# A change to a kernel

A Trainium2 kernel in raw Bass. Each change is traced through the code before it is run; then its result is given, and at the end why.

## The inputs

From the reference program:

~~~python
D_MODEL = 1024
BATCH = 1
SEQ = 256
DEPTH = 1
CHUNK = 64
GM_GROUPS = 8
GM_GROUP_DIM = D_MODEL // GM_GROUPS
GM_WIDTH = GM_GROUPS * GM_GROUP_DIM
GM_BLOCK = 128
DN_HEADS = 8
DN_DK = 128
DN_DV = 128
DN_KEY = DN_HEADS * DN_DK
DN_VAL = DN_HEADS * DN_DV
DN_CONV = 4
MOE_GROUPS = 4
MOE_EXPERTS_PER_GROUP = 8
N_EXPERTS = MOE_GROUPS * MOE_EXPERTS_PER_GROUP
MOE_TOPK = 2
D_EXPERT = D_MODEL // 2
MOE_BLOCK = 128
LN_EPS = 1e-5
RMS_EPS = 1e-6
L2_EPS = 1e-6
DEEPNORM_ALPHA = (2 * DEPTH) ** 0.25
DEEPNORM_BETA = (8 * DEPTH) ** -0.25
IN_SIZES = (2 * GM_WIDTH, 2 * DN_KEY + DN_VAL, DN_VAL, DN_HEADS, DN_HEADS, D_MODEL, D_MODEL)
IN_WIDTH = 2 * GM_WIDTH + 2 * DN_KEY + 2 * DN_VAL + 2 * DN_HEADS + 2 * D_MODEL
DEPTH_2 = 2
EPS = 1e-6
BLOCK = 128
MLA_HEADS = 8
MLA_Q_LORA = 256
MLA_KV_LORA = 128
MLA_NOPE = 64
MLA_ROPE = 32
MLA_V = 64
ROPE_BASE = 10000.0
DIL_HEADS = 8
DIL_HEAD_DIM = 64
DIL_PATTERNS = ((128, 1), (512, 4), (2048, 16))
SWA_Q_HEADS = 16
def setup_inputs(seed=0):
    out = dict(first_inputs(seed))
    for name, value in second_inputs(seed + 1).items():
        if name != "x":
            out[name + "_2"] = value
    return out
def setup_inputs(seed=0):
    import zlib
    import numpy as np
    out = dict(_drawn_inputs(seed))
    spreads = {}
    factors = {'b_in': 8.0,
     'gm_ln_g': 8.0,
     'gm_ln_b': 8.0,
     'gm_b_s': 6.979,
     'dn_norm_w': 8.0,
     'b_rg': 8.0,
     'b_re': 8.0,
     'e_q_norm_2': 7.219,
     'e_kv_norm_2': 4.369,
     'ffn_norm_2': 2.984,
     'o_sinks_2': 3.844}
    for name, (base, spread) in spreads.items():
        noise = np.random.default_rng([zlib.crc32(name.encode()), seed]).standard_normal(out[name].shape)
        drawn = base * np.exp(spread * noise) if base else spread * noise
        out[name] = __import__('jax').numpy.asarray(drawn.astype(out[name].dtype))
    for name, factor in factors.items():
        out[name] = (out[name] * factor).astype(out[name].dtype)
    return out
~~~

## The kernel

This version passes the check below. Parts that the changes do not touch are left out, as marked.

~~~python
from contextlib import ExitStack
import numpy as np
import concourse.bass as bass
from concourse import mybir
F32 = mybir.dt.float32
F16 = mybir.dt.float16
I32 = mybir.dt.int32
U32 = mybir.dt.uint32
F32R = mybir.dt.float32r
ALU = mybir.AluOpType
ACT = mybir.ActivationFunctionType
AX = mybir.AxisListType
P = 128
T = 256
NB = T // P
D = 1024
KD = D // P
# ... lines 18 to 36 left out
LORA = 448
D_FF = 2816
FF_BLOCKS = D_FF // P
MLA_Q, MLA_KV, NOPE, ROPE, VDIM = 256, 128, 64, 32, 64
# ... lines 41 to 47 stand in the diff
MIXER_SLOTS = 4
SLOT = 4096
PAGES = 13
PAGE = KD * T
BANK = 512
# ... lines 53 to 65 left out
CONVS = (("dn_k", 3, 8), ("dn_q", 2, 0), ("dn_v", 4, 16))
N_ROUTER = KD * 36 + ASSIGN + 64 + P
SPAN = P + T
# ... lines 69 to 81 left out
    mult = sum(((dist >= 0) & (dist <= w) & (dist % r == 0)).astype(int) for w, r in ((128, 1), (512, 4), (2048, 16)))
# ... lines 83 to 104 left out
    before = len(items)
# ... lines 106 to 112 left out
def build(nc, io, out, phases=3):
# ... lines 114 to 116 left out
    with ExitStack() as ctx:
# ... lines 118 to 127 left out
        def S(name):
            name = shared(name)[0]
            if name not in sems:
                sems[name] = ctx.enter_context(nc.semaphore(name))
            return sems[name]
        def V(name, n):
            return S(name), shared(name)[1] + n
# ... lines 135 to 146 left out
        psum = ctx.enter_context(nc.psum_tensor("psum", [P, 8, BANK], F32))
# ... lines 148 to 153 left out
        def page(n, count=1):
            return pages[:, n * PAGE:(n + count) * PAGE]
        def fm(n):
            return page(n).rearrange("p (k t) -> p k t", t=T)
        def tm(n):
            return page(n).rearrange("p (b d) -> p b d", b=NB)
# ... lines 160 to 187 left out
        ident, ones = table("identity"), table("ones")
        full = [S(f"bank{b}_full") for b in range(8)]
        free = [S(f"bank{b}_free") for b in range(8)]
# ... lines 191 to 194 left out
        uses = [0] * 8
        place = {}
        released = {}
        def bank_of(name, use=0):
            return psum[:, place[name][0], :]
        def await_full(eng, name):
            b, n = place[name]
            eng.wait_ge(full[b], n)
            return psum[:, b, :]
        def evacuated(name):
            return free[place[name][0]], place[name][1]
        def empty(ins, name):
            ins.then_inc(free[place[name][0]], 1)
        probs = page(6, 2)[:, 0:6 * SPAN].rearrange("p (n h s) -> p n h s", n=3, h=2)
        probs_t = page(6, 2)[:, 6 * SPAN:10 * SPAN].rearrange("p (n h s) -> p n h s", n=2, h=2)
        stats = page(6, 2)[:, 10 * SPAN:10 * SPAN + 3 * 12].rearrange("p (n w h b) -> p n w h b", n=3, w=3, h=2)
# ... lines 211 to 213 left out
        x_part = {"hi": part("x_hi", 9 * PAGE, PAGE).rearrange("p (k t) -> p k t", t=T),
                  "lo": part("x_lo", PAGE, PAGE).rearrange("p (k t) -> p k t", t=T)}
        gu_size, down_size = 2 * KD * P, KD * P
        gu_part = {"hi": [part(f"gu_hi{b}", 5 * PAGE - 2 * b * gu_size, gu_size) for b in range(2)],
# ... lines 218 to 223 stand in the diff
        PARTS = (("hi", "hi"), ("hi", "lo"), ("lo", "hi"))
        def ring_part(name, start, size):
            return nc.alloc_sbuf_tensor_at(name, [P, size], F32R, offset=ring_at + 4 * start)[:]
# ... lines 227 to 242 left out
        page_part = {n: part(f"in{n}", n * PAGE, PAGE).rearrange("p (k t) -> p k t", t=T) for n in (1, 2, 3, 4, 8, 9)}
# ... lines 244 to 252 left out
        rstd, part_mean = tiny[:, 32:34], tiny[:, 34:36]
# ... lines 254 to 265 left out
        class LayerSteps:
            def __init__(self, layer, it=None):
                self.layer, self.it = layer, it
            def at(self, n, each):
                return n if self.it is None else self.it * each + n
            def landed(self, eng, n):
                eng.wait_ge(landed[slot_no(n)], self.at(16 * nth_landing(n), 16))
            def bank(self, eng, sem, base, j, extra):
                eng.wait_ge(sem[j % 3], self.at(base[j % 3] + j // 3 + extra, 2))
            def step(self, eng, name, j):
                eng.wait_ge(S(name), self.at(self.layer * FF_BLOCKS + j + 1, 6))
# ... lines 277 to 280 left out
            def do(self, ins, name=None):
                if name is None:
                    self.n += 1
                    ins.then_inc(self.sem, 1)
                    self.last = (self.sem, self.n)
                elif name in place:
                    empty(ins, name)
                    self.last = (free[place[name][0]], place[name][1])
                else:
                    own = shared(name)[0]
                    self.counts[own] = self.counts.get(own, 0) + 1
                    ins.then_inc(S(name), 1)
                    self.last = (S(name), self.counts[own])
            def settle(self):
                self.eng.wait_ge(*self.last)
        PROJ_BANKS = (0, 1, 2, 3)
        block = ctx.enter_context(nc.Block())
        @block.tensor
        def _(pe):
            turn = [0]
            def take(name, bank=None):
                if bank is None:
                    bank = PROJ_BANKS[turn[0] % len(PROJ_BANKS)]
                    turn[0] += 1
                if uses[bank]:
                    pe.wait_ge(free[bank], uses[bank])
                uses[bank] += 1
                place[name] = (bank, uses[bank])
                return psum[:, bank, :]
            def give(ins, name):
                ins.then_inc(full[place[name][0]], 1)
# ... lines 312 to 317 left out
            def mm(o, lhsT, rhs, start, stop):
                return pe.matmul(o, lhsT, rhs, start=start, stop=stop, skip_group_check=True)
# ... lines 320 to 322 left out
            def split_unit(name, item, pair, high, x, halves=(0, 1), bank=None, ready=None):
# ... lines 324 to 328 left out
                for half in halves:
                    for k in range(KD):
                        if ready and half == 0 and k % 2 == 0:
                            pe.wait_ge(*ready(k // 2))
# ... lines 333 to 346 left out
            def tokens_half(part, i, item, c, high, x, ready=None, width=HALF, blocks=(0, 1), banks=(None, None)):
# ... lines 348 to 355 left out
                for b in blocks:
                    o = take(names[b], banks[b]) if c == 0 else bank_of(names[b])
                    for k4 in range(KD // 2):
                        k = c * KD // 2 + k4
                        if ready and i + b == 0 and k % 2 == 0:
                            pe.wait_ge(*ready(k // 2))
# ... lines 362 to 390 left out
            def transposes(name, srcs, bank=None):
                o = take(name, bank)
                for j, s in enumerate(srcs):
                    last = pe.transpose(o[:, j * P:(j + 1) * P], s, ident)
                give(last, name)
            def idle_products(count, bank):
                if uses[bank]:
                    pe.wait_ge(free[bank], uses[bank])
                for _ in range(count):
                    mm(psum[:, bank, :], ident, tables[:, 0:BANK], True, True)
            def spread(nm, src):
# ... lines 402 to 407 stand in the diff
                    return free[b], n
                return ready
            def split_ready(no):
                return lambda i: (S("h_split"), 4 * no + i + 1)
# ... lines 412 to 434 left out
            for g2 in range(KD // 2):
                o = take(f"spatial{g2}")
                for half in range(2):
                    g = 2 * g2 + half
                    for b in range(NB):
                        dst = o[:, half * T + b * P:half * T + (b + 1) * P]
# ... lines 441 to 548 left out
            for c in range(last_chunk + 1):
# ... lines 550 to 567 left out
                for hh in range(2):
                    o = take(f"o{c}_{hh}")
                    pe.wait_ge(*V("vnew_ready", 2 * c + hh + 1))
                    for j in range(4):
                        hd = 4 * hh + j
                        dst = o[r, j * P:(j + 1) * P]
# ... lines 574 to 592 left out
            for b in range(NB):
                for k in range(KD):
                    if b == 0 and k % 2 == 0:
                        pe.wait_ge(*spread_done("ln1")(k // 2))
# ... lines 597 to 664 left out
            base = list(uses)
# ... lines 666 to 676 left out
            def expert_pair(it, j):
                for r in range(2):
                    pe.wait_ge(free[r], it * ROUND + (j + base[r]))
                    pe.wait_ge(*V("xe_ready", it * (2 * ROUND) + (2 * j + r + 1)))
                    expert_h(r, landed_weights(6 * j + 2 * r, it), 0).then_inc(S("w1_read"), 1)
                    expert_h(r, landed_weights(6 * j + 2 * r + 1, it), 1).then_inc(full[r], 1)
                for r in range(2):
                    pe.wait_ge(free[2 + r], it * (2 * ROUND) + (2 * j + base[2 + r]))
                    scatter(r).then_inc(S("scattered"), 1)
                for r in range(2):
                    pe.wait_ge(free[r], it * ROUND + (j + base[r] + 1))
                    expert_t(r).then_inc(full[2 + r], 1)
                    pe.wait_ge(free[2 + r], it * (2 * ROUND) + (2 * j + base[2 + r] + 1))
                    expert_y(r, landed_weights(6 * j + 4 + r, it)).then_inc(full[2 + r], 1)
# ... lines 691 to 702 left out
            for r in range(2):
                pe.wait_ge(free[2 + r], uses[2 + r])
# ... lines 705 to 707 left out
            with pe.If(most > CAP):
                for c in range(1, MAX_PASSES):
                    pe.wait_ge(*V("more_act", c))
                    slot_products(psum[:, 1, :]).then_inc(S("more_t"), 1)
# ... lines 712 to 726 left out
            for n in range(4):
                pe.sem_inc(full[4 + n], 1)
            if phases < 3:
                return
            pe.wait_ge(free[0], uses[0])
            for n in range(8):
                mm(psum[:, 0, 0:P], ident, ones, True, True)
            def attend(heads, fill, scores_need, values_need):
# ... lines 735 to 746 left out
                for i in range(len(heads) + 2):
# ... lines 748 to 750 left out
                    if i >= 2:
# ... lines 752 to 757 left out
                        for part_, b in enumerate((0, 0, 1)):
                            for h2 in range(2):
                                dst = o[VDIM * h2:VDIM * h2 + VDIM, 0:P] if part_ == 0 else o[VDIM * h2:VDIM * h2 + VDIM, P:T]
# ... lines 761 to 763 left out
                    if 1 <= i <= len(heads):
                        j = i - 1
                        sec, n, _, _ = heads[j]
                        pe.wait_ge(*V(f"{sec}_probs", n + 1))
                        for h2 in range(2):
                            transposes(f"{sec}t{n}_{h2}", [probs[:, j % 3, h2, c * P:(c + 1) * P] for c in range(3)], 4 + h2)
# ... lines 770 to 788 stand in the diff
                    last.then_inc(full[j % 3], 1)
                def down(j, steps):
                    steps.step(pe, "hidden_split", j)
                    steps.step(pe, "down_split", j)
                    end = j == FF_BLOCKS - 1
                    for b in range(4):
                        if j == 0 and uses[4 + b]:
                            pe.wait_ge(free[4 + b], uses[4 + b])
                    for b in range(4):
                        for n, (wp, xp) in enumerate(PARTS):
                            last = mm(psum[:, 4 + b, :], hidden_part[xp][:, j % 3, b % NB * P:(b % NB + 1) * P],
                                      down_part[wp][j % 2][:, b // NB * HALF:(b // NB + 1) * HALF],
                                      j == 0 and n == 0, end and n == 2)
                        if end:
# ... lines 803 to 809 stand in the diff
                    for j in range(2, 8):
                        gate_up(j, LayerSteps(layer, it))
                        down(j - 1, LayerSteps(layer, it))
                for j in range(20, FF_BLOCKS):
                    gate_up(j, LayerSteps(layer))
# ... lines 815 to 874 left out
            def early_fill(i):
# ... lines 876 to 883 left out
                else:
                    tokens_half("e_out", 0, ("e_out", 0), 0, page_high[11], y, split_ready(3), blocks=(i % 2,), banks=(2, 3))
            attend(heads, early_fill, {4: ("qkB_ready", 1), 6: ("qkB_ready", 2)},
# ... lines 887 to 894 stand in the diff
            split_chunk(("o_kv", 0), 0, page_high[5], ("vS",))
            w = {"hi": page_high[5].rearrange("p (k c) -> p k c", c=T), "lo": chunk_of(slot_low[slot_no(item_no[("o_kv", 0)])], 0)}
            o = take("kS")
            for k in range(KD):
                if k % 2 == 0:
                    pe.wait_ge(*spread_done("att1")(k // 2))
# ... lines 901 to 909 left out
            give(last, "vS")
            release(("o_kv", 0), "vS")
            split_unit("qS0", ("o_in", 0), 0, page_high[6], x)
            qS, kS = fm(2), page(11)[:, 0:T]
# ... lines 914 to 920 stand in the diff
                elif i < 3:
                    split_unit("qS2", ("o_in", 1), 0, page_high[4], x, (i - 1,), 3)
                elif i < 5:
                    split_unit("qS3", ("o_in", 1), 1, page_high[3], x, (i - 3,), 2)
                elif i >= 8:
                    tokens_half("o_out", 0, ("o_out", 0), 0, page_high[4], y, split_ready(4), blocks=(i - 8,), banks=(2, 3))
            pe.wait_ge(*V("kvS_ready", 2))
# ... lines 928 to 935 stand in the diff
            st = Steps(act_e, "act_step")
            tables_at = [None]
            def use_tables(name):
                if tables_at[0] != name:
                    tables_at[0] = name
                    if name == "ln_exp":
                        act_e.preload_act_table_set("natural_log_exp_and_others")
                    else:
                        act_e.preload_act_table(name)
# ... lines 945 to 950 left out
            def layer_rstd(no):
                use_tables("ln_exp")
                act_e.wait_ge(*V("layer_stats", no + 1))
# ... lines 954 to 957 left out
            def split_high(count):
                while highs[0] < count:
                    item, c, high, _, size = split_pairs[highs[0]]
# ... lines 961 to 968 left out
                    act_e.activation(high[:, 0:size], slot(n)[:, c * size:(c + 1) * size], ACT.Copy).then_inc(S("w_high"), 1)
# ... lines 970 to 973 left out
            def input_high(dst, src, ready, splits={}, blocks=range(4)):
                for i in blocks:
                    if i in splits:
                        split_high(splits[i])
                    act_e.wait_ge(*ready(i))
                    act_e.activation(dst[:, 2 * i:2 * i + 2, :], src[:, 2 * i:2 * i + 2, :], ACT.Copy).then_inc(S("h_high"), 1)
            def evacuate(part, npairs, dst, func, bias, first=0):
                for n in range(npairs):
                    v = await_full(act_e, f"{part}{n}")
                    k = first + 2 * n
# ... lines 984 to 991 stand in the diff
                    else:
                        for k in (2 * i, 2 * i + 1):
                            act(dst[:, k, :], v[:, k % 2 * T:(k % 2 + 1) * T], ACT.Identity, "spread_high" if k % 2 else None,
                                scale=col(gain, k))
            use_tables("ln_exp")
# ... lines 997 to 1038 left out
            def inverse_norm(part, pg):
# ... lines 1040 to 1042 left out
                for q4 in range(4):
                    act_e.wait_ge(*evacuated(f"{part}_ss{q4}"))
                    dst = page(pg)[:, q4 * BANK:(q4 + 1) * BANK]
                    shift = {"bias": col("qscale")} if part == "q" else {}
                    act(dst, dst, ACT.Exp, f"{part}_inv", scale=-0.5, **shift)
            def silu_block(at):
                act_e.wait_ge(*V("conv_done", at + 1))
                dst = fm(CONVS[at // 8][1])[:, at % 8, :]
                act(dst, dst, ACT.Silu, "v_ready" if at >= 16 else "qk_silu")
            act_e.wait_ge(*V("stage_zero", 6))
            for s, (part, pg, first) in enumerate(CONVS):
                for n in range(4):
# ... lines 1055 to 1063 left out
                    act_e.sem_inc(free[place[name][0]], 1)
# ... lines 1065 to 1155 left out
            base = place["moe_base"]
# ... lines 1157 to 1160 left out
            def expert_pair(it, last=False):
                for r in range(2):
                    act_e.wait_ge(full[r], it + base[r] + 1)
                    act_e.wait_ge(free[r], it + base[r])
                    act_e.activation(silu[:, r, :], psum[:, r, 0:T], ACT.Silu).then_inc(S("silu_ready"), 1)
                for r in range(2):
                    act_e.wait_ge(full[2 + r], it * 2 + base[2 + r] + 1)
                    act_e.activation(actT[:, r, :], psum[:, 2 + r, 0:T], ACT.Copy).then_inc(free[2 + r], 1)
                for r in range(2):
                    act_e.wait_ge(full[2 + r], it * 2 + base[2 + r] + 2)
# ... lines 1171 to 1179 left out
            act_e.wait_ge(full[3], base[3] + EXPERTS)
            with act_e.If(most > CAP):
                act_e.wait_ge(*V("more_split", BUILT))
                with act_e.Fori(0, EXPERTS) as e:
                    for c in range(1, MAX_PASSES):
                        n = e * (MAX_PASSES - 1) + c
                        act_e.wait_ge(*V("more_h", n + 1))
                        act_e.activation(silu[:, 0, :], psum[:, 0, 0:T], ACT.Silu).then_inc(S("more_silu"), 1)
                        act_e.wait_ge(*V("more_t", n + BUILT))
                        act_e.activation(actT[:, 0, :], psum[:, 2, 0:T], ACT.Copy).then_inc(S("more_actT"), 1)
# ... lines 1190 to 1192 left out
                act_e.wait_ge(*V("experts_done", 1))
                act_e.dma_start(page(10), io["c_attn"]).then_inc(S("attn_tables"), 16)
            layer_rstd(2)
# ... lines 1196 to 1209 stand in the diff
                st.settle()
                act(rstd, rstd, ACT.Exp, "norm_rstd", scale=-0.5)
            def attend(heads, sink, between):
                for i in range(len(heads) + 1):
# ... lines 1214 to 1228 left out
                    if i >= 1:
# ... lines 1230 to 1238 left out
                        for h2 in range(2):
                            act_e.sem_inc(free[place[f"{sec}t{n}_{h2}"][0]], 1)
            def gate_up_high(nm, layer, j, steps):
                n = item_no[(nm, 0)] + j
                steps.landed(act_e, n)
                if j >= 2:
                    steps.bank(act_e, full, place[nm], j - 2, 1)
                act_e.activation(gu_part["hi"][j % 2], slot(n)[:, 0:gu_size], ACT.Copy).then_inc(S("gu_high"), 1)
# ... lines 1247 to 1262 stand in the diff
                with act_e.Fori(0, 3) as it:
                    for j in range(2, 8):
                        one(j, LayerSteps(layer, it))
                one(20, LayerSteps(layer))
                if next_pairs:
                    split_high(next_pairs)
                one(21, LayerSteps(layer))
# ... lines 1270 to 1275 stand in the diff
            for b in range(NB):
                v = await_full(act_e, f"lora{b}")
                act(page(2)[:, b * HALF:b * HALF + MLA_Q], v[:, 0:MLA_Q], ACT.Square, accum_out=lora_sums[:, b:b + 1])
# ... lines 1279 to 1309 left out
            for h2 in range(HEADS // 2):
# ... lines 1311 to 1314 left out
                act_e.sem_inc(free[place[f"kA{h2}"][0]], 1)
# ... lines 1316 to 1323 left out
            def early_between(i):
# ... lines 1325 to 1338 left out
                elif i == 8:
                    values_out(1)
                    split_high(MIXER_PAIRS + 10)
            attend([("mla", n) for n in range(HEADS // 2)] + [("dil", n) for n in range(HEADS // 2)], False, early_between)
            input_high(page_part[3], fm(9), early, blocks=(2, 3))
            split_high(MIXER_PAIRS + 11)
# ... lines 1345 to 1352 stand in the diff
            v = await_full(act_e, "kS")
            act(page(11)[:, 0:T], v[:, 0:T], ACT.Copy, "kS")
            v = await_full(act_e, "vS")
# ... lines 1356 to 1365 left out
            late = lambda i: V("swa_o_ready", 2 * i + 2)
            def late_between(i):
# ... lines 1368 to 1370 left out
                elif i == 1:
                    split_high(MIXER_PAIRS + 17)
                elif i == 3:
                    queries_out(2)
                    split_high(MIXER_PAIRS + 18)
                elif i == 5:
# ... lines 1377 to 1391 stand in the diff
        def _(ve):
            st = Steps(ve, "dve_step")
            do, settle = st.do, st.settle
            def bc(ap, axis, shape):
                return ap.unsqueeze(axis).broadcast_to(shape)
            def layer_stats(n, src=None):
                do(ve.bn_stats(bn[:, n % NB, n // NB, :], piece(tm(0), n) if src is None else src))
            def layer_norm(nm, no, gains, banks=None):
# ... lines 1400 to 1410 left out
                ve.wait_ge(*V("norm_rstd", no + 1))
                for n in range(4):
                    h, b = piece(tm(0), n), n % NB
                    if banks:
                        ve.wait_ge(*evacuated(f"{banks}{n}"))
                    else:
                        ve.wait_ge(st.sem, start + n + 1)
# ... lines 1418 to 1425 stand in the diff
                    if gain is None:
                        sl = slice(2 * i, 2 * i + 2)
                        do(ve.tensor_tensor(low[:, sl, :], v.rearrange("p (k t) -> p k t", k=2), high[:, sl, :], ALU.subtract),
                           f"{nm}_T{i}")
                    else:
                        for k in (2 * i, 2 * i + 1):
                            do(ve.scalar_tensor_tensor(low[:, k, :], v[:, k % 2 * T:(k % 2 + 1) * T], col(gain, k), high[:, k, :],
                                                       ALU.mult, ALU.subtract), f"{nm}_T{i}" if k % 2 else None)
            lows = [0]
            def split_low(count):
                while lows[0] < count:
                    item, c, high, _, size = split_pairs[lows[0]]
# ... lines 1438 to 1443 left out
            def input_low(no, low, src, high, blocks=range(4)):
                for i in blocks:
                    ve.wait_ge(S("h_high"), 4 * no + i + 1)
                    sl = slice(2 * i, 2 * i + 2)
                    ve.tensor_tensor(low[:, sl, :], src[:, sl, :], high[:, sl, :], ALU.subtract).then_inc(S("h_split"), 1)
# ... lines 1449 to 1457 left out
            ve.wait_ge(*V("norm_rstd", 1))
# ... lines 1459 to 1463 left out
            do(ve.tensor_tensor(wab_part["lo"], ab[:, 0:P].rearrange("p (k c) -> p k c", k=KD), wab_part["hi"], ALU.subtract),
               "wab_split")
# ... lines 1466 to 1474 left out
                    do(ve.tensor_tensor(h_part["lo"][:, sl, :], h_in[:, sl, :], h_part["hi"][:, sl, :], ALU.subtract), "ln_in_low")
# ... lines 1476 to 1518 left out
            for n in range(4):
# ... lines 1520 to 1527 left out
                ve.wait_ge(free[b_], n_)
# ... lines 1529 to 1560 left out
            for part, off in (("gate_a", 0), ("gate_a_", 2)):
                for n in range(2):
                    b_, n_ = place[f"{part}{n}"]
                    ve.wait_ge(free[b_], n_)
# ... lines 1565 to 1589 left out
            for at in range(24):
# ... lines 1591 to 1598 left out
                dst = fm(CONVS[s][1])[:, k, :]
# ... lines 1600 to 1661 left out
            for c in range(T // CHUNK):
                b, r = c // 2, rows_of(c)
                if c > 0:
                    for hh in range(2):
                        v = await_full(ve, f"ws{c}_{hh}")
                        dst = vn[r, 4 * hh:4 * hh + 4, b, :]
# ... lines 1668 to 1696 left out
            for n in range(4):
# ... lines 1698 to 1700 left out
                settle()
                do(ve.tensor_tensor(page(1)[:, sl], page(1)[:, sl], page(9)[:, sl], ALU.add), "merged")
                if n < 3:
                    split_low(39 + n)
# ... lines 1705 to 1712 stand in the diff
                    h = piece(tm(0), n)
                    if alpha is None:
                        do(ve.tensor_tensor(h, h, v, ALU.add), name)
                    else:
                        do(ve.scalar_tensor_tensor(h, h, alpha, v, ALU.mult, ALU.add), name)
                    settle()
                    stats(n)
# ... lines 1720 to 1848 left out
            base = place["moe_base"]
# ... lines 1850 to 1852 left out
                return ve.scalar_tensor_tensor(y_part["lo"][:, r, :], psum[:, 2 + r, :], gate, y_part["hi"][:, r, :],
                                               ALU.mult, ALU.subtract)
            def expert_pair(it, last=False):
                for r in range(2):
                    ve.wait_ge(*V("silu_ready", it * 2 + r + 1))
                    ve.wait_ge(full[2 + r], it * 2 + base[2 + r])
                    ve.tensor_tensor(acts[:, r, :], silu[:, r, :], psum[:, r, T:2 * T], ALU.mult).then_inc(free[r], 1)
# ... lines 1860 to 1862 left out
                for r in range(2):
                    ve.wait_ge(*V("y_high", it * 2 + r + 1))
                    y_low(r, slot_table[:, 0, bass.ds(it * 2 + (EXPERTS + r), 1)]).then_inc(free[2 + r], 1)
# ... lines 1866 to 1871 left out
            with ve.If(most > CAP):
                for c in range(1, MAX_PASSES):
# ... lines 1874 to 1879 left out
                    slot_gates(c, psum[:, 1, :]).then_inc(S("more_split"), 1)
                ve.wait_ge(*V("more_split", BUILT))
                with ve.Fori(0, EXPERTS) as e:
                    for c in range(1, MAX_PASSES):
                        n = e * (MAX_PASSES - 1) + c
                        ve.wait_ge(*V("more_silu", n))
                        ve.tensor_tensor(acts[:, 0, :], silu[:, 0, :], psum[:, 0, T:2 * T], ALU.mult).then_inc(S("more_act"), 1)
# ... lines 1887 to 1961 left out
            def gate_up_low(nm, j, steps):
                steps.step(ve, "gu_high", j)
                ve.tensor_tensor(gu_part["lo"][j % 2], slot(item_no[(nm, 0)] + j)[:, 0:gu_size],
                                 gu_part["hi"][j % 2], ALU.subtract).then_inc(S("gu_split"), 1)
            def ffn(nm, layer, next_pairs=None):
                base = place[nm]
                silu_buf = page(2)[:, 1280:2048].rearrange("p (r t) -> p r t", t=T)
# ... lines 1969 to 1978 stand in the diff
                    if j >= 3:
                        ve.wait_ge(S(f"{nm}_down"), steps.at(j - 2, 6))
                    ve.tensor_copy(hidden_part["hi"][:, j3, :], hidden[:, j3, :]).then_inc(S("hidden_high"), 1)
                    steps.step(ve, "hidden_high", j)
                    ve.tensor_tensor(hidden_part["lo"][:, j3, :], hidden[:, j3, :], hidden_part["hi"][:, j3, :],
                                     ALU.subtract).then_inc(S("hidden_split"), 1)
# ... lines 1985 to 1991 left out
                one(21, LayerSteps(layer))
                if next_pairs:
                    split_low(next_pairs)
                for n in range(4):
# ... lines 1996 to 2002 stand in the diff
            def token_scale(nm, no):
                ve.wait_ge(*V("norm_rstd", no + 1))
                for n in range(4):
                    do(ve.tensor_scalar(piece(tm(11), n), piece(tm(0), n), rstd[:, n % NB:n % NB + 1], None, ALU.mult),
                       f"{nm}_tokens")
            def count_piece(n):
                ve.sem_inc(S("res"), 1)
# ... lines 2010 to 2046 left out
            def early_lows(i):
                for at, upto in ((0, 6), (2, 7), (4, 8), (6, 9), (8, 10)):
                    if i == at:
                        split_low(MIXER_PAIRS + upto)
                if i == 7:
                    input_low(3, page_part[2], fm(9), page_part[3], (0, 1))
            attend([("mla", n, causal_t, lambda g: 1.0) for n in range(HEADS // 2)] +
                   [("dil", n, dil_t, lambda g: 2.0 ** -(g + 1)) for n in range(HEADS // 2)], False, early_lows)
# ... lines 2055 to 2063 stand in the diff
            split_low(MIXER_PAIRS + 15)
            def late_lows(i):
                for at, upto in ((0, 16), (1, 17), (3, 18), (5, 19)):
# ... lines 2067 to 2081 stand in the diff
            for n in range(4):
                g = page(10)[:, n // NB * HALF:(n // NB + 1) * HALF]
                do(ve.scalar_tensor_tensor(piece(tm(11), n), piece(tm(0), n), rstd[:, n % NB:n % NB + 1], g, ALU.mult, ALU.mult),
                   "final_tokens")
        @block.gpsimd
        def _(pool):
# ... lines 2088 to 2098 left out
            for g in range(2):
                b_, n_ = place[f"qk{g}"]
                pool.wait_ge(full[b_], n_)
# ... lines 2102 to 2108 left out
            if phases >= 2:
                for n in range(4):
                    pool.wait_ge(*V("htm_high", n + 1))
                    st.do(pool.tensor_tensor(piece(htm["lo"], n), piece(tm(0), n), piece(htm["hi"], n), ALU.subtract), "htm_low")
# ... lines 2113 to 2120 left out
                base = place["moe_base"]
                with pool.Fori(0, EXPERTS // 2) as it:
                    for r in range(2):
                        start = pool.value_load(starts[0:1, bass.ds(it * 2 + r, 1)], min_val=0, max_val=ASSIGN)
                        pool.wait_ge(full[r], it + base[r])
                        pool.tensor_copy(xe[:, r, :, :], xs[:, :, bass.ds(start, CAP)]).then_inc(S("xe_ready"), 1)
                most = pool.value_load(starts[0:1, EXPERTS:EXPERTS + 1], min_val=0, max_val=T)
                pool.wait_ge(full[0], base[0] + EXPERTS // 2)
# ... lines 2129 to 2137 left out
        def _(sp):
            for b in range(NB):
                sp.dma_start(tm(0)[:, b, :], io["x"][b * P:(b + 1) * P]).then_inc(S(f"x{b}_landed"), 16)
# ... lines 2141 to 2164 left out
            for n, (name, i) in enumerate(items[:moe_first]):
                load(n, name, i)
                if n == 3:
                    sp.dma_start(page(1), io["ln_in"][0:1, :].partition_broadcast(P)).then_inc(S("ln_in_landed"), 16)
# ... lines 2169 to 2175 left out
            sp.wait_ge(full[b_], n_)
            sp.dma_start(page(10)[:, 0:N_ROUTER], io["router"]).then_inc(S("router_landed"), 16)
            sp.dma_start(page(12), io["ln1"][0:1, :].partition_broadcast(P)).then_inc(S("router_landed"), 16)
            if phases >= 2:
                first_of = lambda i: io[LOADS[i % 6]][2 * (i // 6) + LOAD_OF[i % 6]]
                for i in range(SLOTS):
# ... lines 2182 to 2184 left out
                    else:
                        b_, n_ = place["w_o3" if s == MIXER_SLOTS else "gate_b_1"]
                        sp.wait_ge(full[b_], n_)
# ... lines 2188 to 2190 left out
                sp.wait_ge(full[b_], n_)
# ... lines 2192 to 2195 left out
                sp.wait_ge(full[b_], n_)
                sp.dma_start(spare[7][1], halves_of(first_of(7))[1]).then_inc(spare_landed[7], 16)
                sp.dma_start(spare[8][0], first_of(8)).then_inc(spare_landed[8], 16)
                base = place["moe_base"]
                def consumed(it, u):
# ... lines 2201 to 2203 left out
                    elif x < 4:
                        sp.wait_ge(full[x // 2], it * ROUND + (u // 6 + base[x // 2] + 1))
                    else:
                        sp.wait_ge(full[x - 2], it * (2 * ROUND) + (2 * (u // 6) + base[x - 2] + 2))
                def load_next(it, u):
# ... lines 2209 to 2213 left out
                    else:
                        for dst, piece_ in zip(spare[b], [src] if len(spare[b]) == 1 else halves_of(src)):
                            sp.dma_start(dst, piece_).then_inc(spare_landed[b], 16)
# ... lines 2217 to 2227 left out
                sp.wait_ge(full[3], base[3] + EXPERTS - 2)
                sp.dma_start(page(1), io["ln2"][0:1, :].partition_broadcast(P)).then_inc(S("ln2_landed"), 16)
# ... lines 2230 to 2243 left out
            if phases >= 3:
                for n in range(early + MORE, len(items)):
                    load(n, *items[n])
                    if items[n] == ("ffn1", 4):
                        sp.wait_ge(*V("swa_o_ready", SWA_HEADS // 2))
                        sp.dma_start(page(10)[:, 0:D], io["final"][0:1, :].partition_broadcast(P)).then_inc(S("final_landed"), 16)
            if phases == 3:
                for n in range(4):
                    sp.wait_ge(*V("final_tokens", n + 1))
                    b, half = n % NB, n // NB
                    sp.dma_start(out[b * P:(b + 1) * P, half * HALF:(half + 1) * HALF], piece(tm(11), n)).then_inc(S("stored"), 16)
                sp.wait_ge(*V("stored", 16 * 4))
            else:
                sp.wait_ge(*V("ln1_tokens" if phases == 1 else "ln2_tokens", 4))
                sp.dma_start(out.rearrange("(b p) d -> p b d", p=P), tm(0)).then_inc(S("stored"), 16)
# ... lines 2259 to 2281 left out
def lay_out(inputs, tables, iota):
    f = {k: np.asarray(v) for k, v in inputs.items()}
    blocks = lambda v: np.ascontiguousarray(v).reshape(-1, P).T
# ... lines 2285 to 2319 left out
    both = lambda g, b: np.concatenate([g, b])[None, :]
# ... lines 2321 to 2337 left out
        "o_out": tiles(pairs(f["o_w_out_2"][0]), 512), "ffn0": ffn(0), "ffn1": ffn(1),
# ... lines 2339 to 2352 left out
~~~

## The check

Each version is built for the chip and then run in the instruction-level simulator with its race detector on. The run must end, and the outputs must be finite and agree with the reference within bounds. A version can fail by a data race, a semaphore race, a deadlock, NaN or inf, wrong values, a read of memory that it has not written, or a refusal by the build. The simulator fills memory that was never written with NaN and refuses most reads of bytes that still belong to an earlier tile.

## Change 1, to the kernel above

~~~diff
--- before.py
+++ after.py
@@ -41,7 +41,7 @@
 SWA_HEADS = 16
 ALPHA = 2.0 ** 0.25
 NEG = -1e30
-NORMS = ("ln_in", "ln1", "ln2", "att0", "ffn0", "att1", "ffn1", "final")
+NORMS = ("ln_in", "ln1", "ln2", "att0", "att1", "final")
 SECTIONS = {"mla": HEADS, "dil": HEADS, "swa": SWA_HEADS}
 SLOTS = 6
 MIXER_PAIRS = 44
@@ -218,6 +218,7 @@
                    "lo": [part(f"gu_lo{b}", 6 * PAGE - 2 * b * gu_size, gu_size) for b in range(2)]}
         down_part = {"hi": [part(f"down_hi{b}", 7 * PAGE + 2 * b * down_size, down_size) for b in range(2)],
                      "lo": [part(f"down_lo{b}", 7 * PAGE + (2 * b + 1) * down_size, down_size) for b in range(2)]}
+        rstd_rows = page(2)[:, 3 * T:4 * T]
         hidden = page(12)[:, 2 * T:5 * T].rearrange("p (r t) -> p r t", t=T)
         hidden_part = {"hi": part("hidden_hi", 2 * PAGE, 3 * T).rearrange("p (r t) -> p r t", t=T),
                        "lo": part("hidden_lo", 12 * PAGE + 5 * T, 3 * T).rearrange("p (r t) -> p r t", t=T)}
@@ -402,6 +403,10 @@
                 for i in range(4):
                     pe.wait_ge(*V(f"{nm}_tokens", i // 2 * 2 + 2))
                     transposes(f"{nm}_T{i}", [src[:, b, k * P:(k + 1) * P] for k in (2 * i, 2 * i + 1) for b in range(NB)])
+            def turn_piece(nm, nth, i, bank):
+                if i % 2 == 0:
+                    pe.wait_ge(*V("res", 4 * nth + i + 2))
+                transposes(f"{nm}_T{i}", [tm(0)[:, b, k * P:(k + 1) * P] for k in (2 * i, 2 * i + 1) for b in range(NB)], bank)
             def spread_done(nm):
                 def ready(i):
                     b, n = place[f"{nm}_T{i}"]
@@ -770,19 +775,38 @@
             def ffn(nm, layer):
                 first = item_no[(nm, 0)]
                 base = list(uses)
-                for b in range(3):
-                    if base[b]:
-                        pe.wait_ge(free[b], base[b])
                 place[nm] = tuple(base)
+                def first_gate_up():
+                    steps = LayerSteps(layer)
+                    steps.step(pe, "gu_split", 0)
+                    pe.wait_ge(free[0], base[0])
+                    w = {p_: gu_part[p_][0].rearrange("p (k c) -> p k c", k=KD) for p_ in ("hi", "lo")}
+                    def products(half, ks):
+                        for k in ks:
+                            if half == 0 and k % 2 == 0:
+                                pe.wait_ge(*spread_done(nm)(k // 2))
+                            for n, (wp, xp) in enumerate(PARTS):
+                                last = mm(psum[:, 0, half * T:(half + 1) * T], w[wp][:, k, half * P:(half + 1) * P],
+                                          x_part[xp][:, k, :], half + k + n == 0, k == KD - 1 and n == 2)
+                        return last
+                    products(0, range(4))
+                    for i in (2, 3):
+                        turn_piece(nm, 2 * layer, i, 2 + i)
+                    products(1, range(4))
+                    products(0, range(4, KD))
+                    products(1, range(4, KD)).then_inc(full[0], 1)
+                def rows_of_rstd():
+                    pe.wait_ge(*V("norm_rstd", 5 + 2 * layer))
+                    o = take(f"{nm}_rows", 3)
+                    for b in range(NB):
+                        last = mm(o[:, b * P:(b + 1) * P], rstd[:, b:b + 1].broadcast_to([P, P]), ident, True, True)
+                    give(last, f"{nm}_rows")
                 def gate_up(j, steps):
                     steps.step(pe, "gu_split", j)
-                    if j:
-                        steps.bank(pe, free, base, j, 0)
+                    steps.bank(pe, free, base, j, 0)
                     w = {p_: gu_part[p_][j % 2].rearrange("p (k c) -> p k c", k=KD) for p_ in ("hi", "lo")}
                     for half in range(2):
                         for k in range(KD):
-                            if j == 0 and half == 0 and k % 2 == 0:
-                                pe.wait_ge(*spread_done(nm)(k // 2))
                             for n, (wp, xp) in enumerate(PARTS):
                                 last = mm(psum[:, j % 3, half * T:(half + 1) * T], w[wp][:, k, half * P:(half + 1) * P],
                                           x_part[xp][:, k, :], k == 0 and n == 0, k == KD - 1 and n == 2)
@@ -803,7 +827,8 @@
                             last.then_inc(full[4 + b], 1)
                     if not end:
                         last.then_inc(S(f"{nm}_down"), 1)
-                gate_up(0, LayerSteps(layer))
+                first_gate_up()
+                rows_of_rstd()
                 gate_up(1, LayerSteps(layer))
                 down(0, LayerSteps(layer))
                 with pe.Fori(0, 3) as it:
@@ -887,8 +912,9 @@
                    {0: ("vA_ready", NB), 4: ("vB_ready", 1), 6: ("vB_ready", 2)})
             tokens_half("e_out", 0, ("e_out", 0), 1, page_high[12], y, split_ready(3))
             tokens_half("e_out", 1, ("e_out", 1), 0, page_high[1], y, banks=(0, 1))
+            for i in range(2):
+                turn_piece("ffn0", 0, i, 2 + i)
             tokens_half("e_out", 1, ("e_out", 1), 1, page_high[12], y)
-            spread("ffn0", tm(11))
             ffn("ffn0", 0)
             spread("att1", tm(11))
             x = {"hi": page_part[8], "lo": page_part[9]}
@@ -914,7 +940,7 @@
             vS = page(11)[:, T:2 * T].rearrange("p (b c) -> p b c", b=NB)
             swa = (lambda i: (qS[half_of(i), i // 2, :], kS[half_of(i), :]), lambda g, b: vS[:, b, half_of(g)])
             heads = [("swa", n) + swa for n in range(SWA_HEADS // 2)]
-            y = {"hi": page_part[9], "lo": page_part[8]}
+            y = {"hi": page_part[8], "lo": page_part[2]}
             def late_fill(i):
                 if i == 0:
                     split_unit("qS1", ("o_in", 0), 1, page_high[3], x, bank=2)
@@ -928,8 +954,9 @@
             attend(heads, late_fill, {2 * n: ("qS_ready", n + 1) for n in range(4)}, {})
             tokens_half("o_out", 0, ("o_out", 0), 1, page_high[3], y, split_ready(4))
             tokens_half("o_out", 1, ("o_out", 1), 0, page_high[4], y, banks=(0, 1))
+            for i in range(2):
+                turn_piece("ffn1", 2, i, 2 + i)
             tokens_half("o_out", 1, ("o_out", 1), 1, page_high[3], y)
-            spread("ffn1", tm(11))
             ffn("ffn1", 1)
         @block.scalar
         def _(act_e):
@@ -984,8 +1011,8 @@
                     act(dst[:, k, :], v[:, 0:T], func, bias=col("b_in", bias + k))
                     act(dst[:, k + 1, :], v[:, T:2 * T], func, f"{part}{n}", bias=col("b_in", bias + k + 1))
                     next_high()
-            def spread_high(nm, dst, gain=None):
-                for i in range(4):
+            def spread_high(nm, dst, gain=None, pieces=range(4)):
+                for i in pieces:
                     v = await_full(act_e, f"{nm}_T{i}")
                     if gain is None:
                         act(dst[:, 2 * i:2 * i + 2, :], v.rearrange("p (k t) -> p k t", k=2), ACT.Copy, "spread_high")
@@ -1196,14 +1223,16 @@
             if phases < 3:
                 return
             split_high(MIXER_PAIRS + 2)
-            def token_rstd(no, ready):
-                use_tables("ln_exp")
-                for n in range(4):
+            def token_squares(ready, ns):
+                for n in ns:
                     act_e.wait_ge(*ready(n))
                     act(piece(tm(11), n), piece(tm(0), n), ACT.Square, accum_out=squares[:, n // NB, n % NB:n % NB + 1])
                     if n == 1:
                         st.settle()
                         act(part_mean, squares[:, 0, :], ACT.Identity, scale=1.0 / D, bias=col("eps6"))
+            def token_rstd(no, ready, ns=range(4)):
+                use_tables("ln_exp")
+                token_squares(ready, ns)
                 st.settle()
                 for b in range(NB):
                     act(rstd[:, b:b + 1], squares[:, 1, b:b + 1], ACT.Ln, scale=1.0 / D, bias=part_mean[:, b:b + 1])
@@ -1247,16 +1276,14 @@
             def ffn(nm, layer, next_pairs=None):
                 silu_buf = page(2)[:, 1280:2048].rearrange("p (r t) -> p r t", t=T)
                 def one(j, steps):
-                    if j + 1 < FF_BLOCKS:
+                    if 0 < j < FF_BLOCKS - 1:
                         gate_up_high(nm, layer, j + 1, steps)
                     if j >= 2:
                         act_e.wait_ge(S(f"{nm}_down"), steps.at(j - 1, 6))
                     src = slot(item_no[(nm, 0)] + j)[:, gu_size:gu_size + down_size]
                     act_e.activation(down_part["hi"][j % 2], src, ACT.Copy).then_inc(S("down_high"), 1)
-                    steps.bank(act_e, full, place[nm], j, 1)
-                    if j >= 3:
-                        steps.step(act_e, "hidden_split", j - 3)
-                    act_e.activation(silu_buf[:, j % 3, :], psum[:, j % 3, 0:T], ACT.Silu).then_inc(S(f"{nm}_silu"), 1)
+                    steps.step(act_e, "gate_scaled", j)
+                    act_e.activation(silu_buf[:, j % 3, :], silu_buf[:, j % 3, :], ACT.Silu).then_inc(S(f"{nm}_silu"), 1)
                 use_tables(ACT.Silu)
                 one(0, LayerSteps(layer))
                 one(1, LayerSteps(layer))
@@ -1270,6 +1297,14 @@
                 st.last = (S(f"{nm}_silu"), FF_BLOCKS)
             def residual_ready(nth):
                 return lambda n: V("res", 4 * nth + n + 1)
+            def ffn_inputs(nm, layer, last_product):
+                ready = residual_ready(2 * layer)
+                spread_high(nm, x_part["hi"], nm, (0, 1))
+                token_squares(ready, (0, 1))
+                await_full(act_e, last_product)
+                gate_up_high(nm, layer, 1, LayerSteps(layer))
+                spread_high(nm, x_part["hi"], nm, (2, 3))
+                token_rstd(4 + 2 * layer, ready, (2, 3))
             token_rstd(3, lambda n: V("ln2_tokens", n + 1))
             spread_high("att0", page_part[8], "att0")
             split_high(MIXER_PAIRS + 4)
@@ -1345,8 +1380,7 @@
             await_full(act_e, "dilo3")
             gate_up_high("ffn0", 0, 0, LayerSteps(0))
             split_high(MIXER_PAIRS + 12)
-            token_rstd(4, residual_ready(0))
-            spread_high("ffn0", x_part["hi"], "ffn0")
+            ffn_inputs("ffn0", 0, "e_out3")
             ffn("ffn0", 0, MIXER_PAIRS + 14)
             token_rstd(5, residual_ready(1))
             spread_high("att1", page_part[8], "att1")
@@ -1377,15 +1411,14 @@
                     queries_out(3)
                     split_high(MIXER_PAIRS + 19)
                 elif i in (6, 7):
-                    input_high(page_part[9], fm(12), late, blocks=(i - 6,))
+                    input_high(page_part[8], fm(12), late, blocks=(i - 6,))
             attend([("swa", n) for n in range(SWA_HEADS // 2)], True, late_between)
-            input_high(page_part[9], fm(12), late, blocks=(2, 3))
+            input_high(page_part[8], fm(12), late, blocks=(2, 3))
             split_high(MIXER_PAIRS + 20)
             await_full(act_e, "swao7")
             gate_up_high("ffn1", 1, 0, LayerSteps(1))
             split_high(MIXER_PAIRS + 21)
-            token_rstd(6, residual_ready(2))
-            spread_high("ffn1", x_part["hi"], "ffn1")
+            ffn_inputs("ffn1", 1, "o_out3")
             ffn("ffn1", 1)
             token_rstd(7, residual_ready(3))
         @block.vector
@@ -1418,8 +1451,8 @@
                     do(ve.scalar_tensor_tensor(h, h, rstd[:, b:b + 1], piece(gains, n // NB * NB + 1), ALU.mult, ALU.add),
                        f"{nm}_tokens")
             highs_seen = [0]
-            def spread_low(nm, high, low, gain=None):
-                for i in range(4):
+            def spread_low(nm, high, low, gain=None, pieces=range(4)):
+                for i in pieces:
                     highs_seen[0] += 1
                     v = await_full(ve, f"{nm}_T{i}")
                     ve.wait_ge(*V("spread_high", highs_seen[0]))
@@ -1705,8 +1738,8 @@
             input_low(2, page_part[1], fm(1), page_part[3])
             do(ve.tensor_scalar(alpha_ident, ident, ALPHA, None, ALU.mult))
             split_low(42)
-            def residual(alpha, names, stats, first_pair=None):
-                for n, name in enumerate(names):
+            def residual(alpha, names, stats, first_pair=None, ns=range(4)):
+                for n, name in [(n, names[n]) for n in ns]:
                     if first_pair is not None and n < 2:
                         split_low(first_pair + n + 1)
                     v = await_full(ve, name)
@@ -1969,10 +2002,16 @@
                 def one(j, steps):
                     if j + 1 < FF_BLOCKS:
                         gate_up_low(nm, j + 1, steps)
+                    j3 = j % 3
+                    if j == 0:
+                        v = await_full(ve, f"{nm}_rows")
+                        do(ve.tensor_copy(rstd_rows, v[:, 0:T]), f"{nm}_rows")
+                        settle()
+                    steps.bank(ve, full, base, j, 1)
+                    ve.tensor_tensor(silu_buf[:, j3, :], psum[:, j3, 0:T], rstd_rows, ALU.mult).then_inc(S("gate_scaled"), 1)
                     steps.step(ve, "down_high", j)
                     ve.tensor_tensor(down_part["lo"][j % 2], slot(item_no[(nm, 0)] + j)[:, gu_size:gu_size + down_size],
                                      down_part["hi"][j % 2], ALU.subtract).then_inc(S("down_split"), 1)
-                    j3 = j % 3
                     ve.wait_ge(S(f"{nm}_silu"), steps.at(j + 1, 6))
                     ve.tensor_tensor(hidden[:, j3, :], silu_buf[:, j3, :], psum[:, j3, T:2 * T], ALU.mult).then_inc(free[j3], 1)
                     steps.bank(ve, free, base, j, 1)
@@ -1996,7 +2035,7 @@
                     b = 4 + n
                     ve.wait_ge(full[b], base[b] + 1)
                     h = piece(tm(0), n)
-                    do(ve.tensor_tensor(h, h, psum[:, b, :], ALU.add))
+                    do(ve.scalar_tensor_tensor(h, psum[:, b, :], rstd[:, n % NB:n % NB + 1], h, ALU.mult, ALU.add))
                     settle()
                     ve.sem_inc(free[b], 1)
                     ve.sem_inc(S("res"), 1)
@@ -2055,9 +2094,9 @@
             input_low(3, page_part[2], fm(9), page_part[3], (2, 3))
             split_low(MIXER_PAIRS + 11)
             gate_up_low("ffn0", 0, LayerSteps(0))
-            residual(None, [f"e_out{n}" for n in range(4)], count_piece, MIXER_PAIRS + 10)
-            token_scale("ffn0", 4)
-            spread_low("ffn0", x_part["hi"], x_part["lo"], "ffn0")
+            for pieces in ((0, 1), (2, 3)):
+                residual(None, [f"e_out{n}" for n in range(4)], count_piece, MIXER_PAIRS + 10, pieces)
+                spread_low("ffn0", x_part["hi"], x_part["lo"], "ffn0", pieces)
             ffn("ffn0", 0, MIXER_PAIRS + 14)
             token_scale("att1", 5)
             spread_low("att1", page_part[8], page_part[9], "att1")
@@ -2067,15 +2106,15 @@
                     if i == at:
                         split_low(MIXER_PAIRS + upto)
                 if i == 7:
-                    input_low(4, page_part[8], fm(12), page_part[9], (0, 1))
+                    input_low(4, page_part[2], fm(12), page_part[8], (0, 1))
             attend([("swa", n, swa_t, lambda g: 2.0 ** (-0.5 * (g // 2 + HEADS * (g % 2) + 1))) for n in range(SWA_HEADS // 2)],
                    True, late_lows)
-            input_low(4, page_part[8], fm(12), page_part[9], (2, 3))
+            input_low(4, page_part[2], fm(12), page_part[8], (2, 3))
             split_low(MIXER_PAIRS + 20)
             gate_up_low("ffn1", 0, LayerSteps(1))
-            residual(None, [f"o_out{n}" for n in range(4)], count_piece, MIXER_PAIRS + 19)
-            token_scale("ffn1", 6)
-            spread_low("ffn1", x_part["hi"], x_part["lo"], "ffn1")
+            for pieces in ((0, 1), (2, 3)):
+                residual(None, [f"o_out{n}" for n in range(4)], count_piece, MIXER_PAIRS + 19, pieces)
+                spread_low("ffn1", x_part["hi"], x_part["lo"], "ffn1", pieces)
             ffn("ffn1", 1)
             ve.wait_ge(*V("final_landed", 16))
             ve.wait_ge(*V("norm_rstd", 8))
~~~

### Trace

1. Hunks in order.
 - NORMS loses ffn0 and ffn1.
 - rstd_rows takes page 2, columns 768 to 1023.
 - turn_piece is added: it waits on res and transposes tm(0) into a named bank.
 - PE ffn: first_gate_up uses bank 0 plus T2 and T3 in banks 4 and 5, rows_of_rstd uses bank 3, and the start waits are removed.
 - T0 and T1 go to banks 2 and 3 before the last `tokens_half`. The late y moves from pages 9/8 to 8/2.
 - ACT: spread_high takes pieces, token_squares is split off, silu works in place after gate_scaled, and ffn_inputs is added.
 - DVE: spread_low and residual take pieces, gate_scaled is produced, and the final add is scaled by rstd.

2. Is the NORMS cut consistent with the counts? `{nm}_tokens` is no longer produced or awaited for ffn0 and ffn1, while att1 and final remain. The mapping in `shared` is left out. The norm_rstd numbers are explicit: no=4 gives 5 and no=6 gives 7, and rows_of_rstd waits for 5 and 7. These agree.

3. Does rstd_rows overlap anything? hidden_hi is page 2, 0 to 767, and silu_buf is 1280 to 2047. 768 to 1023 is disjoint from both. Its first write follows `await_full(ve, f"{nm}_rows")`, and `settle()` waits on free[3] before the first read. Closed.

4. Is the algebra right? lhsT is rstd broadcast over columns and rhs is ident, so every output row holds rstd by token. The gate is scaled before silu. The up half stays unscaled, and its missing factor is applied per token in the final `scalar_tensor_tensor`. In tm layout the token is the partition and b = n % NB, so rstd[:, n % NB] is the matching scalar.

5. Can turn_piece deadlock? T0 waits for res 2 (layer 0) or 10 (layer 1), from residual pieces 0 and 1 on products already issued. T2 waits for 4 or 12. DVE reaches pieces 2 and 3 after spread_low(0, 1), which needs T0, T1 and spread_high. e_out2/o_out2 and e_out3/o_out3 are issued on PE before ffn. gu_split for j=0 comes from an earlier gate_up_low. DVE one(0) needs gu_high for j=1, which ACT issues before T2. No cycle appears.

6. Can writing x_part disturb the remaining products? x hi is page 9 and lo is page 1. The half using page_high[1] is issued before T0. The Trainium skill says matmuls complete in program order, so a full T0 means those reads ended. The last e_out half uses page_high[12] with y in pages 2 and 3. The last o_out half uses page_high[3] with y in pages 8 and 2. gu_hi1 is page 3, and ACT awaits e_out3 or o_out3 before writing it. Closed.

7. Does the new late y low in page 2 hit qS? At DVE i=7, pieces 0 and 1 write k 0 to 3, holding heads 0 to 7 (pairs 0 to 3). Those scores were consumed as probs long before. Pieces 2 and 3 come after attend, when every score has been used. Closed.

8. Are the gate banks counted correctly? For j=0, 1, 2 the PE waits for free of banks 0, 1, 2 at base. T0's use of bank 2 is already in base because it is taken before `base = list(uses)`. DVE waits for full at base+1 for j=0 and base+2 for j=3. Bank 3's extra use is not touched by j % 3.

9. Are banks 4 and 5 counted the same way? PE runs `base = list(uses)` and `place[nm] = tuple(base)`, and only afterwards first_gate_up calls `turn_piece(nm, 2 * layer, i, 2 + i)` for i=2 and 3. `take` then does `uses[bank] += 1` on banks 4 and 5. With uses[4] = U at entry, place[nm][4] = U while T2 holds use U+1. `give` raises full[4] to U+1.

10. PE's down(0) reads `free[4 + b], uses[4 + b]` at its own call, that is U+1, so it correctly waits for T2 to be emptied. Its products accumulate in bank 4 from j=0 to 21, and only the end does `last.then_inc(full[4 + b], 1)`, making U+2.

11. Which value does the reader want? DVE has `base = place[nm]` and, after one(21), `ve.wait_ge(full[b], base[b] + 1)` with b=4, so U+1. T2's transposes met that before the first down. The same happens on bank 5 through T3. Banks 6 and 7 have no extra take and wait for the true increment.

12. Does anything else hold DVE back until down(21) ends? In one(21) the last action is the hidden low subtract, incrementing hidden_split to 22 for layer 0 or 44 for layer 1. PE's down(21) starts only after `steps.step(pe, "hidden_split", j)` with exactly that value. For ffn1 next_pairs is None, so DVE goes straight to n=0 and reads psum bank 4 in the scaled add. Meanwhile PE issues three products into the bank with K=128 and N=512. DVE's {nm}_down wait at j=21 covers only down(18). No printed wait covers down(21). For ffn0, split_low(next_pairs) may delay the read, but its printed purpose is weight splitting and not PE completion.

13. What is the consequence? A VectorE read of bank 4 runs unordered with TensorE writes to the same bank and partitions. The skill's PSUM page calls any such overlap a PSUM_COLLISION, and a read that slips in before the writes would drop terms of block 21. `ve.sem_inc(free[b], 1)` also reports the bank empty early.

14. Do the new operands look legal? The gate multiply reads one PSUM tensor and one SBUF tensor. The final add reads one PSUM tensor, an SBUF tensor and an SBUF pointer scalar. In-place silu follows gate_scaled, with the next overwrite three blocks later, after DVE's own hidden product. ACT rewrites rstd only after all four res counts. Nothing is met earlier than step 12.

15. Forecast: the stale place[nm] counts for banks 4 and 5 leave the end-of-ffn reads unordered with down(21), first met in ffn0. A race detector should report this before values are compared. Wrong values are the secondary result. Seen as semaphores, both full increments come in PE order and the low threshold is simply already met, so a data race fits better than a semaphore race.

Verdict before the run: it fails with a data race (chance of passing: 4 in 100).

### Result

The version failed with a data race.

~~~text
PsumBankConflict: PSUM bank conflict (core 0): DVE READ(psum) and the earlier PE WRITE(psum) both use PSUM bank 4, partitions 0-31, and nothing orders them: the earlier instruction is PE instruction #6442 and engine DVE is only synchronized with PE instructions through #6439.
Prior Instruction I-5500 :  PE Matmult out=[dt.float32@psum_set+2048:[[4096, 128], [1, 512]]] in=[dt.float32r@down_lo0_57_set:[[1024, 128], [1, 512]], dt.float32r@hidden_hi_59_set+512:[[768, 128], [1, 128]]] start_tensor_calc=False stop_tensor_calc=False tile_size=(128, 128) tile_position=(0, 0) 
Current Instruction I-9767 : DVE TensorScalarPtr wait:S[bank4_full]>=22 out=[dt.float32@pages_set:[[26624, 128], [1, 512]]] in=[dt.float32@psum_set+2048:[[4096, 128], [1, 512]], dt.float32@tiny_set+32:[[48, 128], [1, 1]], dt.float32@pages_set:[[26624, 128], [1, 512]]] op0=AluOpType.mult reverse0=False op1=AluOpType.add reverse1=False apply_transpose=False is_tensor_scalar_addr=False is_scalar_tensor_tensor=True is_tensor_tensor_scan=False negate_second_output=False  update:S[dve_step]++1
~~~

## Trying a fix

Steps 9 to 11 found it: bank4_full>=22 is `base[4] + 1`, already met by T2. One detail differs from step 12: down_lo0 with hidden_hi+512 means j even and j % 3 = 2, so PE #6442 is down(20)'s third bank-4 product; #6439 fits gate_up(21)'s end.

~~~diff
--- before.py
+++ after.py
@@ -776,5 +776,4 @@
                 first = item_no[(nm, 0)]
                 base = list(uses)
-                place[nm] = tuple(base)
                 def first_gate_up():
                     steps = LayerSteps(layer)
@@ -830,4 +829,6 @@
                 first_gate_up()
                 rows_of_rstd()
+                base[:] = uses
+                place[nm] = tuple(base)
                 gate_up(1, LayerSteps(layer))
                 down(0, LayerSteps(layer))
~~~

The snapshot now follows the takes of T2, T3 and the rstd rows, so DVE waits for 23 on bank 4, and likewise past T3 on bank 5: the end of down(21). Banks 0 to 2 are not taken in between, so the gate counts stay. The left-out end of ffn may compute uses from base; updating base in place serves that too. A hidden fault in the layers after the stop remains possible. Chance of passing: 80 in 100.

The patched version passed the check.

The run confirms that with the later snapshot the final reads are ordered after the down products, in both calls of `ffn`; the patched version was not run on a chip. It cures the fault and keeps what the change set out to do: the early T0 to T3 transposes stay. Reading #6439 as gate_up(21)'s end rests partly on the left-out end of `ffn`, as does the remark that this end may compute `uses` from `base`.

## Why change 1 failed

A full count of `base[b] + 1` names a bank's final product only if the snapshot behind it includes each earlier use of that bank. Here the stale one let T2 and T3 satisfy the waits meant for the down products on banks 4 and 5. Before the change, `spread` took its banks before `ffn`, so base + 1 meant the final product.

The counting follows from `take`, `give` and the snapshot in the code; that the read must be ordered after the products comes from the message and the Trainium skill's PSUM page. A chip would be harmed too, by PSUM_COLLISION and wrong reads if the accesses overlap, or by a partial sum if the read is early (not run).

The trace in hindsight. The forecast of a data race was right, and steps 9 to 11 decided it. Steps 12 and 15 name only down(21) as the write, while the reported write is down(20): its operands fit j = 2, 8, 14 or 20, and DVE's `{nm}_down` wait, which reaches down(18), covers the first three only. Step 13's loss of "terms of block 21" is therefore too small: block 20 is exposed as well. Step 2 leaned on the left-out `shared`, and step 12's remark on `split_low` rested partly on left-out lines. The message does not name the `ffn` it met, but its `bank4_full>=22` is ffn0's `base[4] + 1` and not ffn1's, so "first met in ffn0" holds. The patched version's pass showed no second fault behind this one.

To carry over. When a change adds a `take`/`give` on a bank after a snapshot of `uses`, recount every wait, on any engine, built from that snapshot, above all a final `base[b] + 1`.
